# A change to a kernel

A Trainium2 kernel in Tile. Each change is traced through the code before it is run; then its result is given, and at the end why.

## The inputs

From the reference program:

~~~python
D_MODEL = 1024
BATCH = 1
SEQ = 2048
DEPTH = 1
DEC_BATCH = 8
DEC_SEQ = 1
PAST_LEN = 16384
PAGE_SIZE = 128
D_MIX = D_MODEL
C_CONV = D_MIX // 2
CONV_WIDTH = 31
DN_HEADS = 4
DN_DK = (D_MIX - C_CONV) // DN_HEADS
DN_DV = DN_DK
DN_QK = DN_HEADS * DN_DK
DN_V = DN_HEADS * DN_DV
QKV_COLS = 2 * DN_QK + DN_V
SHORT_CONV = 4
DN_CHUNK = 64
N_MEM = 256
MEM_HEADS = 4
MEM_HD = D_MODEL // MEM_HEADS
D_FF = -(-8 * D_MODEL // (3 * 256)) * 256
O_GLU_A = 0
O_GLU_B = C_CONV
O_QKV = 2 * C_CONV
O_Z = O_QKV + QKV_COLS
O_BETA = O_Z + DN_V
O_DECAY = O_BETA + DN_HEADS
IN_COLS = O_DECAY + DN_HEADS
kernel_name = 'hymba_conformer_gdn_memxattn_step'
~~~

The reference program's inputs, by name, type and shape:

~~~text
x_prompt: float32 [1, 2048, 1024]
x_sample: float32 [8, 1, 1024]
mem_prompt: float32 [1, 256, 1024]
cache_conv: float32 [1, 8, 30, 512]
state_short_conv: float32 [1, 8, 3, 1536]
state_delta: float32 [1, 8, 4, 128, 128]
cache_mem_k: float32 [1, 8, 256, 4, 256]
cache_mem_v: float32 [1, 8, 256, 4, 256]
norm_mix: float32 [1, 1024]
w_in: float32 [1, 1024, 3080]
conv_w: float32 [1, 31, 512]
conv_b: float32 [1, 512]
conv_ln_g: float32 [1, 512]
conv_ln_b: float32 [1, 512]
sc_w: float32 [1, 4, 1536]
a_log: float32 [1, 4]
dt_bias: float32 [1, 4]
dn_norm: float32 [1, 128]
w_out: float32 [1, 1024, 1024]
norm_mem_q: float32 [1, 1024]
norm_mem_kv: float32 [1, 1024]
w_mq: float32 [1, 1024, 1024]
w_mk: float32 [1, 1024, 1024]
w_mv: float32 [1, 1024, 1024]
w_mo: float32 [1, 1024, 1024]
norm_ffn: float32 [1, 1024]
w_gate: float32 [1, 1024, 2816]
w_up: float32 [1, 1024, 2816]
w_down: float32 [1, 2816, 1024]
norm_f: float32 [1024]
~~~

## The kernel

This version passes the check below. Parts that the changes do not touch are left out, as marked.

~~~python
from contextlib import ExitStack
import concourse.bass as bass
import concourse.tile as tile
from concourse import mybir
from concourse.masks import make_identity
from concourse._compat import with_exitstack
F32 = mybir.dt.float32
F32R = mybir.dt.float32r
AF = mybir.ActivationFunctionType
ALU = mybir.AluOpType
AX = mybir.AxisListType
P = 128
# ... lines 13 to 15 left out
TB = 512
# ... lines 17 to 26 left out
MH = 4
MD = 256
DFF = 2816
NF = DFF // P
# ... lines 31 to 33 left out
HALO = 32
SLACK = 2000.0
VEC = (
    ("norm_mix", KC), ("norm_mem_q", KC), ("norm_mem_kv", KC), ("norm_ffn", KC), ("conv_b", 4), ("conv_ln_g", 4),
    ("conv_ln_b", 4), ("dn_norm", 1), ("norm_f", KC),
)
PAIRS = [(b, b + 1) for b in range(0, NB, 2)]
NG = NF // 2
NW = 6
NT2 = 28
NACT = 22
DEC_A = 1
DEC_Q = (0, 13)
DEC_O = (1, 12)
# ... lines 48 to 53 stand in the diff
NPA = 5
DSL = 1000.0
NSL = 300.0
NRAW = 11
class Clock:
    def __init__(self):
        self.at = {"pe": 0.0, "act": 0.0, "dve": 0.0, "pool": 0.0, "sp": 0.0, "dma": 0.0}
        self.ready, self.used = {}, {}
        self.table = None
        self.ring, self.nbank = {}, {"mm": 3, "s": 3, "o": 1, "cv": 1}
        self.held = set()
    def when(self, aps):
        return max([self.ready.get(a.name, 0.0) for a in aps], default=0.0)
    def bank_free(self, tag):
        names, n = self.ring.get(tag, []), self.nbank[tag]
# ... lines 69 to 71 left out
        return self.used[last] + 60 if last in self.used and last not in self.held else float("inf")
    def run(self, eng, ns, ins, out, lat=70.0):
        t = max(self.at[eng], self.when(ins), self.ready.get("free " + out.name, 0.0))
        self.at[eng] = t + ns
        for a in ins:
            self.used[a.name] = max(self.used.get(a.name, 0.0), t + ns)
        self.ready[out.name] = max(self.ready.get(out.name, 0.0), t + ns + lat)
# ... lines 79 to 85 left out
class Engine:
    def __init__(self, real, name, clock):
        self.real, self.name, self.clock = real, name, clock
    def __getattr__(self, op):
        f = getattr(self.real, op)
        def call(**kw):
# ... lines 92 to 94 left out
            src = kw.get("in_", kw.get("in0"))
            n = max(elems(out), elems(src)) if src is not None else elems(out)
            if self.name == "act":
                ns = 80 + 0.86 * n + 93 * (len(ins) - 1) + (60 if kw.get("accum_out") is not None else 0)
                t = SETS.get(kw.get("func"))
# ... lines 100 to 102 left out
            elif self.name == "dve":
                fast = op in ("tensor_copy", "tensor_scalar") and src.space != bass.MemoryType.PSUM
                ptr = any(hasattr(kw.get(k), "shape") for k in ("scalar", "scalar1"))
                ns = (125 if ptr else 65) + n * (6.2 if op == "reciprocal" else 0.53 if fast else 1.05)
            else:
                ns = 300 + n * 165 if kw.get("op") == ALU.pow else 120 + n * (2.2 if op == "tensor_tensor" else 3.4)
            self.clock.run(self.name, ns, ins, out)
            if kw.get("accum_out") is not None:
                self.clock.ready[kw["accum_out"].name] = self.clock.ready[out.name]
            return r
        return call
class Sched:
# ... lines 115 to 121 left out
    def vt(self):
        return self.clock.at["pe"]
    def add(self, gen, slack=-20.0, first=False):
        lane = [gen, self.vt, gen.__name__, slack]
        self.lanes.insert(0 if first else len(self.lanes), lane)
        return lane
    def due(self, w, slack):
        if isinstance(w, tuple):
            kind, n = w
            if kind == "dve":
                return self.clock.at["dve"] <= self.vt + n
            if kind == "ps":
                return self.clock.bank_free(n) <= self.vt + 20
            return self.room[kind]() >= n
        if isinstance(w, list):
            return self.clock.when(w) + slack <= self.vt
        if callable(w):
            return w()
        return w <= self.vt
    def tick(self):
# ... lines 142 to 144 left out
        for lane in list(self.lanes):
            while lane[0] is not None and self.due(lane[1], lane[3]):
                try:
                    w = next(lane[0])
                    if isinstance(w, (int, float)):
                        w = self.vt + max(w, 1.0)
                    elif not (isinstance(w, (tuple, list)) or callable(w)):
# ... lines 152 to 159 left out
    def wait(self, until):
        while self.vt < until:
# ... lines 162 to 164 left out
            if self.vt < until:
                d = min(100.0, until - self.vt)
                self.clock.at["pe"] += d
    def until(self, cond, why):
        t0 = self.vt
        while not cond():
            assert not self.busy
            self.hook()
            self.tick()
            if not cond():
                self.clock.at["pe"] += 50.0
                if self.vt > t0 + 2e6:
                    raise RuntimeError(why)
    def finish(self, *lanes):
        for lane in lanes:
            self.until(lambda: lane[0] is None, "finish " + lane[2])
# ... lines 181 to 186 left out
def hybrid_step(ctx: ExitStack, tc: tile.TileContext, i: dict, o: list):
    nc = tc.nc
    C = Clock()
    V, A, G = Engine(nc.vector, "dve", C), Engine(nc.scalar, "act", C), Engine(nc.gpsimd, "pool", C)
    GS = nc.gpsimd
    S = Sched(C)
    def dma(out, in_, after=0.0):
        nc.sync.dma_start(out=out, in_=in_)
        n = 4
        for x in out.shape:
            n *= x
        C.at["sp"] = max(C.at["sp"] + 60, C.when([in_]), after)
        C.at["dma"] = max(C.at["dma"], C.at["sp"] + 1100) + max(n / 360.0, 60.0)
        C.ready[out.name] = max(C.ready.get(out.name, 0.0), C.at["dma"] + 1650)
        C.used[in_.name] = max(C.used.get(in_.name, 0.0), C.at["dma"])
    def mm(out, lhsT, rhs, start, stop, skip=False):
        n = elems(rhs)
        four = lhsT.dtype == F32 or n < 256
        S.wait(max(C.when([lhsT, rhs]), C.ready.get("free " + out.name, 0.0) if start else 0.0))
        nc.tensor.matmul(out, lhsT, rhs, start=start, stop=stop, skip_group_check=skip)
        C.run("pe", 3 + max(n, 64) * (4 if four else 1) / 2.4, [lhsT, rhs], out, 90.0)
    def transpose(out, in_, identity):
        S.wait(max(C.when([in_]), C.ready.get("free " + out.name, 0.0)))
        nc.tensor.transpose(out, in_, identity)
        C.run("pe", 110.0, [in_], out, 90.0)
    cst = ctx.enter_context(tc.tile_pool(name="cst", bufs=1))
    sm = ctx.enter_context(tc.tile_pool(name="sm", bufs=2))
    wpool = ctx.enter_context(tc.tile_pool(name="wpool", bufs=NW))
    rpool = ctx.enter_context(tc.tile_pool(name="rpool", bufs=NRAW))
# ... lines 216 to 219 left out
    dram = ctx.enter_context(tc.tile_pool(name="dram", bufs=1, space=bass.MemoryType.DRAM))
    W2 = 520
    uid = [0]
    def nm(s):
        uid[0] += 1
        return f"{s}_{uid[0]}"
    live = {"t2": set(), "act": set()}
    S.room = {"t2": lambda: NT2 - len(live["t2"]), "act": lambda: NACT - len(live["act"])}
    def t2(name, shape=(P, TB), dt=F32):
        n = 1
        for x in shape[1:]:
            n *= x
        t = t2pool.tile([P, W2], dt, tag="t2", name=nm(name))
        live["t2"].add(t.name)
        assert len(live["t2"]) <= NT2, sorted(live["t2"])
        v = t[: shape[0], :n]
        if len(shape) == 3:
            v = v.rearrange("p (a b) -> p a b", a=shape[1])
        return v
# ... lines 239 to 243 left out
    def drop(*tiles):
        for t in tiles:
            kind = "t2" if t.name in live["t2"] else "act"
            live[kind].remove(t.name)
    def need(kind, n):
        S.until(lambda: S.room[kind]() >= n, "need " + kind)
    def ps(name, tag="s", shape=(P, TB)):
# ... lines 251 to 253 left out
        t = psum.tile([P, 512], F32, tag=tag, name=nm(name), bufs=C.nbank[tag])
        v = t[: shape[0], :n]
        at = C.bank_free(tag)
        C.ready["free " + v.name] = 0.0 if at == float("inf") else at
        C.ring.setdefault(tag, []).append(v.name)
        if len(shape) == 3:
            v = v.rearrange("p (a b) -> p a b", a=shape[1])
        elif len(shape) == 4:
            v = v.rearrange("p (a b c) -> p a b c", a=shape[1], b=shape[2])
        return v
    def small(name, shape, tag=None, bufs=None, dt=F32):
        return sm.tile(list(shape), dt, tag=tag or name, name=nm(name), bufs=bufs)
    def const(name, shape, dt=F32):
        return cst.tile(list(shape), dt, tag=name, name=name)
# ... lines 268 to 270 left out
    x_first = [t2("xf") for _ in range(KC)]
# ... lines 272 to 275 left out
    for name, n_ in VEC:
        vcol_at[name] = rows
        rows += n_
    vcol_t = const("vcol", [P, rows])
    load_first((0,))
    dma(vcol_t, i["vec"])
    ones = const("ones", [P, P])
    GS.memset(ones, 1.0)
    ident = const("ident", [P, P])
    make_identity(nc, ident)
    ex = const("ex", [P, 13])
    GS.memset(ex[:, 0:4], 0.5)
    GS.memset(ex[:, 4:8], -1.0)
    GS.memset(ex[:, 8:13], -0.5)
    nhalf = ex[:, 8:12]
    def vcol(name, k):
        return vcol_t[:, vcol_at[name] + k : vcol_at[name] + k + 1]
    def vcols(name, n):
# ... lines 294 to 312 stand in the diff
    plan = Plan()
    def cols(w, c0):
        for half in range(2):
            plan.append((w, "c", c0, half))
    def rows_(w, r0s, c0, wd=TB):
        for r in r0s:
            plan.append((w, "r", r, c0))
    CAT = [4, 5, 6, 7, 0, 1, 2, 3]
    STEPS = ("h0", "h1", "h2", "z0", "h3", "z1", "g0", "g1", "z2", "g2", "g3", "z3")
    for pair in PAIRS:
        for st in STEPS:
            k = int(st[1])
            if st[0] == "h":
                at = [O_QKV // P + g + k for g in (H, 0, 2 * H)]
                if k == 0:
                    for half in range(2):
                        plan.extend(("w_in", "c", c0, half) for c0 in at)
# ... lines 330 to 332 left out
            elif st[0] == "z":
# ... lines 334 to 346 left out
    def square_plan(w, order, dec):
        if dec:
            for half in range(2):
                for m in range(2):
                    plan.append((w, "q", m, tuple(order[4 * half : 4 * half + 4])))
        else:
            rows_(w, order, 0)
        for m in range(2 if dec else 4, KC):
            for half in range(2):
                plan.append((w, "q", m, tuple(order[4 * half : 4 * half + 4])))
    def ffn_steps(b):
        steps = [("Q1", 0)]
        hold = HOLD if b == NB - 2 else 0
        for f in range(NF):
            if f and not early:
                steps.append(("Q1", f))
            g = NG - 2 if f == NF - 1 else f // 2 - 1 if f % 2 == 0 and 0 < f < NF - 2 else None
            if g is not None and g >= NG - hold:
                g = None
            dec = [w for w, (db, f0) in (("w_mq", DEC_Q), ("w_mo", DEC_O)) if db == b and f0 <= f < f0 + KC]
            steps += [("P5", f), ("P6", f)]
            steps += [("dec", dec[0], 2 * (f - (DEC_Q if dec[0] == "w_mq" else DEC_O)[1]) + n) for n in range(2) if dec]
            steps += [("Q2", f), ("Q3", f), ("Q7", f)]
            early = g is None and f + 1 < NF
            if early:
                steps.append(("Q1", f + 1))
            if g is not None:
                steps.append(("down", g, 0))
            steps.append(("P4", f))
            if g is not None:
                steps += [("down", g, j) for j in range(1, KC // 2)]
        if not hold and b != NB - 1:
            steps += [("down", NG - 1, j) for j in range(KC // 2)]
        return steps
    PROD = {"P5": 0, "P6": 1, "Q3": 2, "Q7": 3}
    def ffn_key(st, f):
        if st in PROD:
            return ("sums", "c", f, PROD[st])
# ... lines 385 to 412 stand in the diff
        for hp in range(2):
            rows_("wk", range(KC), hp * TB)
        square_plan("vp", list(range(KC)), False)
    out_plan(0)
    att_plan(0)
    out_plan(1)
    for b in range(NB):
        ffn_plan(b)
        if b + 1 < NB:
            att_plan(b + 1)
        if b + 2 < NB:
            out_plan(b + 2)
        elif b + 1 < NB:
# ... lines 426 to 505 stand in the diff
            self.pump()
# ... lines 507 to 513 stand in the diff
                self.split()
# ... lines 515 to 520 stand in the diff
    ws = WS()
    S.hook = ws.pump
    def tick():
        ws.pump()
        S.tick()
    def get_cols(w, c0):
        return [ws.get(w, "c", c0, half) for half in range(2)]
    def wk(wt, part, kc):
        return wt[kc // 4][:, part, (kc % 4) * P : (kc % 4 + 1) * P]
    def split_ps(src, dst_hi, dst_lo, scale=None):
        if scale is None:
            A.activation(out=dst_hi, in_=src, func=AF.Copy)
            V.tensor_tensor(out=dst_lo, in0=src, in1=dst_hi.bitcast(F32), op=ALU.subtract)
        else:
            A.activation(out=dst_hi, in_=src, func=AF.Copy, scale=scale)
            V.scalar_tensor_tensor(out=dst_lo, in0=src, scalar=scale, in1=dst_hi.bitcast(F32), op0=ALU.mult, op1=ALU.subtract)
# ... lines 537 to 542 left out
    def pm(name, shape=(P, TB), more=()):
        tags = ["mm", *more]
        if not any(c[0] is not None for c in convs):
            tags.append("cv")
        if not any(c[0] is not None for c in chains):
            tags.append("o")
        free_at = lambda: min(C.bank_free(t) for t in tags)
        if free_at() == float("inf"):
            S.until(lambda: free_at() < float("inf"), "bank")
        free = {t: max(C.bank_free(t), S.vt) for t in tags}
        return ps(name, min(tags, key=lambda t: free[t]), shape)
    def gemm_cols(name, wt, src, dec=False, ks=range(KC), free=2, first=0):
        spans = spans_of(dec) if dec else [(0, TB)]
        more = ["s"] if dec and ("late" not in src or "rsb" in src) else []
        pts = [pm(name, (P, hi - lo), more) for lo, hi in spans]
        for n_, k in enumerate(ks):
            if k not in src:
                S.until(lambda: k in src, "operand " + name)
            three(pts, wk(wt, 0, first + n_), wk(wt, 1, first + n_), src[k], spans, n_ == 0, n_ == len(ks) - 1)
# ... lines 562 to 564 left out
    def three(pts, wh, wl, x, spans, first, last, skip=False):
        for w_, part in ((wh, 0), (wh, 1), (wl, 0)):
            for pt, (lo, hi) in zip(pts, spans):
                mm(pt, w_, x[:, part, lo:hi], first and w_ is wh and part == 0, last and w_ is wl, skip)
    def square(x, n=TB):
        j = t2("sqj")[:, :n]
        A.activation(out=j, in_=x, func=AF.Square, scale=1.0 / 32.0)
        return j
    def rstd(sqs, n):
# ... lines 574 to 577 left out
        for t in range(nt):
            for k, s_ in enumerate(sqs):
# ... lines 580 to 584 left out
        G.tensor_tensor(out=r, in0=m, in1=ex[:, 8 : 8 + nt], op=ALU.pow)
        yield r
        return r
    def spread(r, n, both=False, spare=RES):
# ... lines 589 to 598 left out
        A.activation(out=rb_, in_=pb, func=AF.Copy)
# ... lines 600 to 603 left out
    def norm_raw(xs, gain, res, keep, split=True, rows_too=False, adder=None, spare=RES):
        acc = None
        for k, (ok, x) in enumerate(xs):
# ... lines 607 to 609 left out
            if split:
                yield ("act", 1)
                a = act("hT")
                split_ps(x, a[:, 0, :TB], a[:, 1, :TB], scale=None if gain is None else vcol(gain, k))
# ... lines 614 to 618 left out
            if acc is None:
                acc = j
            else:
                (adder or (G if k < KC - 1 else V)).tensor_tensor(out=acc, in0=acc, in1=j, op=ALU.add)
# ... lines 623 to 627 left out
    def norm_in(b, res, go=1):
# ... lines 629 to 631 left out
        for k in range(KC):
            while len(xs) < min(k + 4, KC):
                yield ("t2", 1 + RES)
# ... lines 635 to 642 left out
            yield ("t2", 1 + RES)
            j = square(x)
            drop(x)
            if acc is None:
                acc = j
            else:
                G.tensor_tensor(out=acc, in0=acc, in1=j, op=ALU.add)
# ... lines 650 to 653 left out
    def norm_mem(res):
        acc = None
        for j in range(KC // 2):
            yield ("t2", 2 + RES)
# ... lines 658 to 667 left out
            if acc is None:
                acc = sq
            else:
                G.tensor_tensor(out=acc, in0=acc, in1=sq, op=ALU.add)
                drop(sq)
        res["rs"] = yield from rstd([acc[:, c * NM : (c + 1) * NM] for c in range(2)], NM)
    def tiny_bcast_rsqrt(sq, n, groups, scale, eps, name):
        yield ("ps", "s")
        pc = ps(name + "c", shape=(P, 1))
        for g, s_ in enumerate(sq):
# ... lines 678 to 681 left out
        G.tensor_tensor(out=r[:n, :], in0=m[:n, :], in1=ex[:n, 8:9], op=ALU.pow)
# ... lines 683 to 697 left out
    def ride1(h, a):
        hi, lo = a[:, 0, TB : TB + DEC], a[:, 1, TB : TB + DEC]
        V.tensor_copy(out=hi, in_=h)
        V.tensor_tensor(out=lo, in0=h, in1=hi.bitcast(F32), op=ALU.subtract)
# ... lines 702 to 704 left out
    def dec_split(h, hd):
        n = h.shape[1]
        V.tensor_copy(out=hd[:, :n, 0:DEC], in_=h)
        V.tensor_tensor(out=hd[:, :n, DEC:16], in0=h, in1=hd[:, :n, 0:DEC].bitcast(F32), op=ALU.subtract)
# ... lines 709 to 727 left out
    def softplus_g(x, shape, out):
        n = shape
        def s_(name):
            return small("sp" + name, n)
# ... lines 732 to 734 left out
        A.activation(out=e, in_=nx, func=AF.Exp)
# ... lines 736 to 740 left out
        s2 = s_("s2")
# ... lines 742 to 754 left out
    def dec_mixer():
        yield ("t2", 1 + RES)
        tmp = t2("dtmp", (P, 64, DEC))
        def part(lo, n):
            return tmp[:, lo : lo + n, :]
        u = small("ud", [P, 4, DEC], bufs=1)
        A.activation(out=u, in_=pdec[:, 4:8, :], func=AF.Sigmoid)
# ... lines 762 to 764 left out
        A.activation(out=eb[:, 4:8], in_=bdd[:, 0:4], func=AF.Sigmoid)
# ... lines 766 to 788 left out
        t_ = small("cd2", [P, 4, DEC], bufs=1)
# ... lines 790 to 806 left out
        A.activation(out=c, in_=c, func=AF.Silu)
# ... lines 808 to 821 left out
        A.activation(out=qkv, in_=qkv, func=AF.Silu)
        zd = small("zd", [P, 4, DEC], bufs=1)
        A.activation(out=zd, in_=pdec[:, 20:24, :], func=AF.Silu)
# ... lines 825 to 835 left out
        A.activation(out=eb[:, 0:4], in_=eb[:, 0:4], func=AF.Exp)
# ... lines 837 to 861 left out
        vt = t2("vt", (16, TB), dt=F32R)
# ... lines 863 to 921 left out
        A.activation(out=bds, in_=pb_, func=AF.Copy)
# ... lines 923 to 925 left out
        A.activation(out=beta, in_=bd2[:, :, 0:4], func=AF.Sigmoid)
# ... lines 927 to 942 left out
        A.activation(out=neg, in_=gcol, func=AF.Exp)
        V.tensor_scalar(out=neg, in0=neg, scalar1=-1.0, scalar2=None, op0=ALU.mult)
        egl = small("egl", [P, NT, H], bufs=NB)
        A.activation(out=egl, in_=gl, func=AF.Exp)
        egt = small("egt", [P, NT, H], bufs=NB)
        A.activation(out=egt, in_=pg[:, 1, :].rearrange("p (t h) -> p t h", h=H), func=AF.Exp)
# ... lines 949 to 957 left out
        res.update(beta=beta, g=g, gcol=gcol, neg=neg, egl=egl, egt=egt)
# ... lines 959 to 965 left out
        A.activation(out=acc, in_=um_[:, 0:TB], func=AF.Identity, scale=cw[:, ct, 0:1], bias=vcol("conv_b", ct))
# ... lines 967 to 974 left out
        A.activation(out=res, in_=acc, func=AF.Copy)
# ... lines 976 to 978 left out
    def conv_block(b):
# ... lines 980 to 983 left out
        for t in range(NT):
            sl = slice(b * TB + t * P, b * TB + (t + 1) * P)
# ... lines 986 to 1021 left out
        for pt, lo, hi in pts:
# ... lines 1023 to 1025 left out
    def short_conv(pts, hT, ch, b):
        need("t2", 2)
        raw = t2("raw", (P, TB + 3))
        acc = t2("acc")
        evac(raw[:, 3:], pts, hT)
        A.activation(out=acc, in_=raw[:, 3:], func=AF.Copy, scale=scw[:, ch, 3:4])
        G.tensor_copy(out=raw[:, 0:3], in_=halo[:, ch, :])
        G.tensor_copy(out=halo[:, ch, :], in_=raw[:, TB : TB + 3])
# ... lines 1034 to 1084 left out
    def dn_front(h, b, sc, prev, out):
# ... lines 1086 to 1093 left out
        for t_, g in ((kT, H), (qT, 0), (vT, 2 * H)):
# ... lines 1095 to 1131 left out
        G.tensor_tensor(out=s12, in0=s12, in1=ex[:, 0:12], op=ALU.pow)
        brk = small("brk", [P, NT], bufs=NFR)
        G.tensor_tensor(out=brk, in0=s12[:, 4:8], in1=beta, op=ALU.mult)
        A.activation(out=du, in_=du, func=AF.Exp)
        qg = rb.rearrange("p a b -> p (a b)")
        A.activation(out=qg, in_=qg, func=AF.Exp)
        yield [vT, s12, qg]
        G.tensor_tensor(out=qg, in0=qg, in1=qT, op=ALU.mult)
# ... lines 1140 to 1181 left out
        yield lambda: prev is None or "done" in prev
        yield [Tm, lt, W]
        u1 = u1s[0]
        def left(x, s):
            return x.rearrange("p c (b e s) -> p c b e s", e=2, s=s)[:, :, :, 0, :]
        for s in LEV:
# ... lines 1188 to 1192 left out
            V.tensor_tensor(out=left(u1, s), in0=left(pu, s), in1=msk, op=ALU.mult)
            yield u1
            yield ("ps", "s")
            pu = ps("pu2", shape=(P, NT, P))
            if s == LEV[-1]:
                for c in range(NT):
                    mm(pu[0:64, c, 64:P], u1[:, c, 0:64], W[:, c, 64:P], True, True)
                V.tensor_copy(out=W[0:64, :, 64:P], in_=pu[0:64, :, 64:P])
                break
            for c in range(NT):
                mm(pu[:, c, :], W[:, c, :], u1[:, c, :], True, True)
            V.tensor_tensor(out=left(Tm, s), in0=left(pu, s), in1=left(Tm, s), op=ALU.add)
# ... lines 1205 to 1211 left out
            A.activation(out=W, in_=pt, func=AF.Copy)
            yield W
        drop(lt, Tm)
        out.update(kd=kd, vn=vn, W=W, at=at, qg=qg, kT=kT, s12=s12, brk=brk, held=held, done=True)
    def dn_chain(h, b, f, sc, prev, out):
        yield lambda: "done" in f and (prev is None or "done" in prev)
        yield lambda: (h, b) in zdone
        neg, egt = sc["neg"][:, :, h], sc["egt"][:, :, h]
        kT, kd, vn, W, at, qg, s12, brk = (f[k] for k in ("kT", "kd", "vn", "W", "at", "qg", "s12", "brk"))
        yield ("ps", "o")
        po = ps("po", tag="o", shape=(P, NT, DK))
        C.held.add(po.name)
# ... lines 1224 to 1241 left out
            Sn = sm.tile([P, DK], F32, tag=f"S{h}", name=nm("S"), bufs=2)
# ... lines 1243 to 1252 left out
        fronts.pop()
        osc = t2("osc", (P, NT, DK))
        cq = small("cq", [P, NT])
        G.tensor_scalar(out=cq, in0=s12[:, 8:12], scalar1=float(DK) ** -0.5, scalar2=None, op0=ALU.mult)
        fc = small("fc", [P, NT])
        G.tensor_tensor(out=fc, in0=cq, in1=cq, op=ALU.mult)
        G.tensor_tensor(out=fc, in0=fc, in1=m4, op=ALU.mult)
        G.tensor_scalar(out=fc, in0=fc, scalar1=1.0 / DK, scalar2=1e-6, op0=ALU.mult, op1=ALU.add)
        G.tensor_tensor(out=fc, in0=fc, in1=nhalf, op=ALU.pow)
        G.tensor_tensor(out=fc, in0=fc, in1=cq, op=ALU.mult)
        yield fc
        V.tensor_tensor(out=osc, in0=po, in1=bc(fc, 2, [P, NT, DK]), op=ALU.mult)
        C.held.remove(po.name)
        out["done"] = True
        yield ("t2", 1 + RES)
# ... lines 1268 to 1282 left out
    def mem_t(kv, hf, mt, res):
# ... lines 1284 to 1294 left out
        for hh in range(2):
            a = res[2 * hf + hh]
            hi, lo = (a[:, l, :TB].rearrange("p (c m) -> p c m", c=2)[:, :, mt * P : (mt + 1) * P] for l in range(2))
            split_ps(pt[:, 2 * hh : 2 * hh + 2, :], hi, lo)
        res["n"] = res.get("n", 0) + 1
    kv_done, act_keep, fronts = [], [0], []
    xt_ = {}
    def load_x(b, cat=None):
        xs = []
        yield lambda: cat is None or len(cat) == KC
        for k in range(KC):
            yield ("t2", 1 + RES)
# ... lines 1307 to 1309 left out
    def cat_prep(b, res):
        order = [4, 5, 6, 7, 0, 1, 2, 3]
        for kc in order:
# ... lines 1313 to 1322 left out
            A.activation(out=a[:, 0, :TB], in_=c, func=AF.Copy)
            V.tensor_tensor(out=a[:, 1, :TB], in0=c, in1=a[:, 0, :TB].bitcast(F32), op=ALU.subtract)
            drop(c)
            if b == 0:
                yield lambda: ldm[0] is None
# ... lines 1328 to 1330 left out
    S.add(norm_raw([(0, lambda k=k: x_first[k]) for k in range(KC)], "norm_mix", hT, False, rows_too=True, adder=V), 300.0)
    ws.limit = 3
    ws.pump()
    load_first((1, 2, 3))
    ws.limit = 6
    ws.pump()
    load_first((4, 5, 6, 7))
    ws.limit = len(plan.raws)
# ... lines 1339 to 1363 left out
    A.activation(out=nea, in_=nea, func=AF.Exp)
    V.tensor_scalar(out=nea, in0=nea, scalar1=-1.0, scalar2=None, op0=ALU.mult)
    wbd = const("wbd", [P, KC, 16], F32R)
    A.activation(out=wbd[:, :, 0:8], in_=wraw, func=AF.Copy)
    V.tensor_tensor(out=wbd[:, :, 8:16], in0=wraw, in1=wbd[:, :, 0:8].bitcast(F32), op=ALU.subtract)
    drop(wraw)
    halo = const("halo", [P, 12, 3])
    GS.memset(halo, 0.0)
    Sst = {}
    for h in range(H):
        Sst[h] = sm.tile([P, DK], F32, tag=f"S{h}", name=nm("S"), bufs=2)
        GS.memset(Sst[h], 0.0)
    uT = [dram.tile([P, HALO + SEQ], F32, tag=f"uT{k}", name=f"uT{k}") for k in range(4)]
    cvT = dram.tile([4, P, SEQ], F32, tag="cvT", name="cvT")
    catc = dram.tile([4, P, SEQ], F32, tag="catc", name="catc")
    catT = [catc[k] for k in range(4)] + [dram.tile([P, SEQ], F32, tag=f"catT{k}", name=f"catT{k}") for k in range(4, 8)]
    qkvd = {(ch, b): dram.tile([P, TB], F32, tag=f"q{ch}_{b}", name=f"q{ch}_{b}") for ch in range(12) for b in range(NB)}
# ... lines 1381 to 1387 stand in the diff
    zl = [dram.tile([32, 2064], F32, tag=f"zl{k}", name=f"zl{k}") for k in range(NZ)]
    zw = [dram.tile([32, 2064], F32, tag=f"zw{k}", name=f"zw{k}") for k in range(NZ)]
    zt_ = [dram.tile([32, 2064], F32, tag=f"zt{k}", name=f"zt{k}") for k in range(NZ)]
    qdd = dram.tile([DEC, D], F32, tag="qdd", name="qdd")
    zt = t2("zt", (P, 516))
    GS.memset(zt, 0.0)
    for k in range(4):
        dma(uT[k][:, 0:HALO], zt[:, 0:HALO])
    for k in range(NZ):
        for z in (zw[k], zt_[k]):
            dma(z.rearrange("a b -> (a b)").rearrange("(p x) -> p x", p=P), zt)
    drop(zt)
    u1s = [const("u1", [P, NT, P])]
# ... lines 1401 to 1404 left out
    def before(d, b, h):
        return d.get((b - 1, h) if b % 2 else (b + 1, h - 1) if h else (b - 1, H - 1))
    def first_items(items, hT):
        pts = [ps("hd", tag="mm") for _ in items]
        wts = [[], [], []]
        for half in range(2):
            for n_, (_, c0, _) in enumerate(items):
                wts[n_].append(ws.get("w_in", "c", c0, half))
            for kc in range(4 * half, 4 * half + 4):
                S.until(lambda: kc in hT, "first norm")
                for n_, pt in enumerate(pts):
                    three([pt], wk(wts[n_], 0, kc), wk(wts[n_], 1, kc), hT[kc], [(0, TB)], kc == 0, kc == KC - 1)
                    tick()
        for pt, (_, _, then) in zip(pts, items):
# ... lines 1419 to 1438 left out
    def glub_then(k):
        def then(b, pts, dp):
# ... lines 1441 to 1444 left out
            evac(sg, pts, hTs[b], AF.Sigmoid)
            G.tensor_tensor(out=sg, in0=sg, in1=hTs[b]["rsb"], op=ALU.mult)
        return then
    def glua_then(k):
        def then(b, pts, dp):
            if b == DEC_A:
                V.tensor_copy(out=pdec[:, k, :], in_=dp)
            sg = sgs_.pop(b)
            for pt, lo, hi in pts:
                V.tensor_tensor(out=sg[:, lo:hi], in0=pt, in1=sg[:, lo:hi], op=ALU.mult)
            dma(uT[k][:, HALO + b * TB : HALO + (b + 1) * TB], sg)
            udone.add((k, b))
            if b == NB - 1:
                S.add(conv_tail(k, sg))
# ... lines 1459 to 1464 stand in the diff
        if pair[0] == 0:
            hTs[1] = {"late": True}
            S.add(norm_in(1, hTs[1], lambda: KC - 1 in hT), NSL, True)
        for st in STEPS:
            if st == STEPS[-KA]:
                act_keep[0] = NACT
            if st == STEPS[1]:
                act_keep[0] = 0
            if st == STEPS[-NAHEAD] and pair != PAIRS[-1]:
                nxt = (pair[0] + 2, pair[1] + 2)
                hTs.update((b, {"late": True}) for b in nxt)
                S.add(chain_of(*[norm_in(b, hTs[b]) for b in nxt]), NSL, True)
            k = int(st[1])
            if st[0] == "h":
                items = [("hd", O_QKV // P + g + k, q_then(g + k)) for g in (H, 0, 2 * H)]
            elif st[0] == "z":
# ... lines 1481 to 1483 left out
            if st == "h0":
                if pair[0] == 0:
                    wts = first_items(items, hT)
                else:
                    wts = [[], [], []]
                    for half in range(2):
                        for n_, (_, c0, _) in enumerate(items):
                            wts[n_].append(ws.get("w_in", "c", c0, half))
                for b in pair[pair[0] == 0 :]:
                    if b == DEC_A:
                        S.until(lambda: hdn_ready and KC - 1 in hTs[b], "decode norm")
                        dec_ride(hdn, hTs[b])
                    for wt, (name, c0, then) in zip(wts, items):
                        then(b, *gemm_cols(name, wt, hTs[b], b == DEC_A, free=2 if b == pair[1] else 0))
                for b in pair:
                    S.add(scalars(b, hTs[b], scs_[b]), SLACK)
                    convs.append(S.add(conv_block(b), SLACK))
            elif st == STEPS[-2]:
                late = [(get_cols("w_in", it[1]), it) for it in items]
            elif st == STEPS[-1]:
# ... lines 1504 to 1513 left out
            if st[0] == "h":
                for b in pair:
                    S.add(dn_front(k, b, scs_[b], before(fr_, b, k), fr_[b, k]), SLACK)
                    chains.append(S.add(dn_chain(k, b, fr_[b, k], scs_[b], before(ch_, b, k), ch_[b, k]), SLACK))
            if st == "g0" and pair == PAIRS[-1]:
                mT = {}
                S.add(norm_mem(mT), NSL, True)
        if DEC_A in pair:
            ldm = S.add(dec_mixer(), SLACK)
        for b in pair:
            S.until(lambda: "beta" in scs_[b], "scalars")
# ... lines 1525 to 1529 left out
    S.until(lambda: KC - 1 in mT, "mem norm")
    kvT = [{}, {}]
    for wi, w in enumerate(("w_mk", "w_mv")):
        for hf in range(2):
            pts = [ps("mkv", tag="mm") for mt in range(2)]
            for kc in range(KC):
                wt = ws.get(w, "r", kc, hf * TB)
# ... lines 1537 to 1543 left out
            for mt in range(2):
                need("t2", 2)
                kv = t2("kv")
                S.until(lambda: "rs" in mT, "mem norm")
                A.activation(out=kv, in_=pts[mt], func=AF.Copy, scale=mT["rs"][:, mt : mt + 1])
                dst = o[5 + wi][0, 0].rearrange("m h e -> m (h e)")
                dma(dst[mt * P : (mt + 1) * P, hf * TB : (hf + 1) * TB], kv)
                S.add(mem_t(kv, hf, mt, kvT[wi]), SLACK)
    drop(*[mT["tile", j] for j in range(KC // 2)])
    ws.pool_lo = None
    def joined(dst, rows, c0, pt, scale=None):
        need("t2", 1)
        y = t2("jn")
        if scale is None:
            A.activation(out=y, in_=pt, func=AF.Copy)
        else:
            A.activation(out=y, in_=pt, func=AF.Copy, scale=scale)
        dma(dst[0, rows * P : (rows + 1) * P, c0 : c0 + TB], y)
        drop(y)
    S.until(lambda: kvT[0].get("n") == 4, "keys")
    for dh in range(2):
        for hp in range(2):
            wts = [ws.get("w_mqT", "r", e, dh * TB) for e in range(4 * hp, 4 * hp + 4)]
            for k in range(4):
# ... lines 1568 to 1574 left out
                joined(wsrc["wk"], 4 * dh + k, hp * TB, pt, vcol("norm_mem_q", 4 * dh + k))
            ws.free(4)
    drop(*[kvT[0][h] for h in range(MH)])
    S.until(lambda: kvT[1].get("n") == 4, "values")
    for h in range(MH):
        for dh in range(2):
            wts = [ws.get("w_mo", "r", 2 * h + c, dh * TB) for c in range(2)]
            for mc in range(2):
# ... lines 1583 to 1590 left out
                joined(wsrc["vp"], 2 * h + mc, dh * TB, pt)
# ... lines 1592 to 1594 left out
    def add_x(xs, m, pts, dp):
        for pt, lo, hi in pts:
            V.tensor_tensor(out=xs[m][:, lo:hi], in0=pt, in1=xs[m][:, lo:hi], op=ALU.add)
        if dp is not None:
            V.tensor_tensor(out=xd[:, m, :], in0=dp, in1=xd[:, m, :], op=ALU.add)
    def square_gemm(w, src, order, xs, done, dec, apart):
# ... lines 1601 to 1603 left out
        def others():
            own = all(kc in src for kc in order) and xs()
            return (["s"] if own else []) + (["cv", "o"] if own or apart() else [])
        for m in range(n0):
            if m == n0 - 1:
                S.until(lambda: any(C.bank_free(t) < 1e12 for t in ("mm", *others())), "fourth bank")
            pts.append([pm("rg", (P, hi - lo), others() if len(spans) * m + k > 2 else []) for k, (lo, hi) in enumerate(spans)])
        for n_, kc in enumerate(order):
            if not dec:
                wt = ws.get(w, "r", kc, 0)
            elif n_ % 4 == 0:
                wts = [ws.get(w, "q", m, tuple(order[n_ : n_ + 4])) for m in range(n0)]
            S.until(lambda: kc in src, "operand " + w)
            for m in range(n0):
                t_, at = (wts[m], n_ % 4) if dec else (wt, m)
                wh, wl = t_[:, 0, at * P : (at + 1) * P], t_[:, 1, at * P : (at + 1) * P]
                three(pts[m], wh, wl, src[kc], spans, n_ == 0, n_ == KC - 1)
                if n_ == KC - 1:
                    S.until(lambda: xs(), "x")
                    add_x(xs(), m, *parts(pts[m], dec))
                    done.add(m)
# ... lines 1625 to 1627 left out
            elif n_ % 4 == 3:
                ws.free(n0)
        for m in range(n0, KC):
            wt = [ws.get(w, "q", m, tuple(order[4 * half : 4 * half + 4])) for half in range(2)]
            add_x(xs(), m, *gemm_cols("rg", wt, src, dec, order))
            done.add(m)
        drop(*[src[kc] for kc in order])
# ... lines 1635 to 1637 left out
    def dec_row(w, n, hd, then, at=[]):
        hf, kc = n // KC, n % KC
        if kc == 0:
            S.until(lambda: not any(c[0] is not None for c in convs) and C.bank_free("cv") < 1e12, "bank")
            at[:] = [ps("dr", "cv", (16, TB))]
        wt = ws.get(w, "r", kc, hf * TB)
# ... lines 1644 to 1647 left out
        if kc == KC - 1:
            need("t2", 1)
            r = t2("dr", (16, TB))
            A.activation(out=r, in_=at[0], func=AF.Copy)
# ... lines 1652 to 1671 left out
    def dec_attend():
# ... lines 1673 to 1676 left out
        for b in range(DEC):
            for hf in range(2):
                yield ("t2", 3 + RES)
# ... lines 1680 to 1704 left out
        A.activation(out=pe, in_=psc, func=AF.Exp, scale=1.0 / 16.0, bias=mx, accum_out=sd)
# ... lines 1706 to 1714 left out
        for mc in range(2):
            GS.memset(pbs[mc].bitcast(F32), 0.0)
            src = pp[:, mc, :].rearrange("p (b h) -> p b h", h=MH)
            for l in range(2):
                first = pbs[mc][:, 0:504].rearrange("p (b x) -> p b x", x=72)
                last = pbs[mc][:, 504:512].unsqueeze(1)
                for v, sv in ((first, src[:, 0:7, :]), (last, src[:, 7:8, :])):
                    hi = v[:, :, 0:MH]
# ... lines 1723 to 1727 left out
        for hf in range(2):
            yield ("ps", "o")
            po = ps("podd", tag="o", shape=(64, TB))
            for b in range(DEC):
                for mc in range(2):
                    yield ("t2", 3 + RES)
                    vt, vh, vl = t2("vtd"), t2("vth", dt=F32R), t2("vtl", dt=F32R)
# ... lines 1735 to 1790 left out
    def norm_res(xs, done, gain, res, rows_too, split=True):
# ... lines 1792 to 1904 left out
    def ffn_norm(b, done, op):
# ... lines 1906 to 1910 left out
        def parts_of(a, src, lo=None):
            hi, lo = a[:, 0, : src.shape[1]], a[:, 1, : src.shape[1]]
            A.activation(out=hi, in_=src, func=AF.Copy)
            V.tensor_tensor(out=lo, in0=src, in1=hi.bitcast(F32), op=ALU.subtract)
        for k in range(4):
# ... lines 1916 to 1927 left out
            ts = [t2("tt", (P, 520)) for _ in range(2)]
# ... lines 1929 to 1936 left out
            for name, src in (("x0", x0a), ("x1", x1[:, : 2 * w]), ("t12", ts[0][:, : 2 * w]), ("t34", ts[1][:, : 2 * w])):
# ... lines 1938 to 1940 left out
                    op["tiles"].append(a)
                if name == "x0":
# ... lines 1943 to 1947 left out
                    hi, lo = (a[:, l, at : at + w] for l in range(2))
# ... lines 1949 to 1958 left out
    def ffn(b, op, go_on):
# ... lines 1960 to 2009 left out
                    drop(*op["tiles"])
# ... lines 2011 to 2018 left out
        def add_half(m, pts):
            for n_, pt in enumerate(pts):
                lo, hi = n_ * TB // 2, (n_ + 1) * TB // 2
# ... lines 2022 to 2098 left out
    ops = {b: {"tiles": []} for b in range(NB)}
# ... lines 2100 to 2102 left out
    def output(b):
        done = set()
# ... lines 2105 to 2117 left out
        ws.pool_lo, ws.ahead = "near", 8
        rest = ffn(b, ops[b], go[b])
        ws.pool_lo, ws.ahead = False, 4
# ... lines 2121 to 2181 left out
~~~

## The check

Each version is built for the chip and then run in the instruction-level simulator with its race detector on. The run must end, and the outputs must be finite and agree with the reference within bounds. A version can fail by a data race, a semaphore race, a deadlock, NaN or inf, wrong values, a read of memory that it has not written, or a refusal by the build. The simulator fills memory that was never written with NaN and refuses most reads of bytes that still belong to an earlier tile. Tile gives a tile its slot at its first write; tiles of one tag take their slots in the order in which the code first writes them, while other ready work may be reordered; a deadlock over slots is found when the kernel is built.

## Change 1, to the kernel above

~~~diff
--- before.py
+++ after.py
@@ -48,6 +48,7 @@
 DEC_F = 2
 HOLD = 3
 RES = 5
+SUMS_AT, SUMS_GAP, SPARE = 40000.0, 5000.0, 2
 NAHEAD = 3
 NFR = 3
 KA = 5
@@ -294,19 +295,12 @@
         return vcol_t[:, vcol_at[name] : vcol_at[name] + n]
     class Plan(list):
         def __init__(self):
-            self.raws, self.raw_of, self.uses = [], [], []
-        def raw(self, *what):
-            self.raws.append(what)
-            self.uses.append(0)
-            if what[0] == "sum":
-                for k in what[1:3]:
-                    self.uses[k] += 1
-            return len(self.raws) - 1
-        def append(self, key, raw=None):
+            self.raws, self.raw_of = [], []
+        def append(self, key):
             super().append(key)
-            raw = self.raw("dma", *key) if raw is None else raw
-            self.raw_of.append(raw)
-            self.uses[raw] += 1
+            self.raw_of.append(len(self.raws))
+            if key[0] != "sums":
+                self.raws.append(key)
         def extend(self, keys):
             for key in keys:
                 self.append(key)
@@ -385,28 +379,13 @@
         w, half = {"Q1": ("w_gate", 0), "Q2": ("w_gate", 1), "P4": ("w_up", 1)}[st]
         return (w, "c", f, half)
     def ffn_plan(b):
-        at = {}
         for st, f, *j in ffn_steps(b):
             if st == "down":
                 plan.append(("w_down", "d", f, j[0]))
             elif st == "dec":
                 plan.append((f, "r", j[0] % KC, j[0] // KC * TB))
-            elif b:
+            else:
                 plan.append(ffn_key(st, f))
-            else:
-                if st == "Q1":
-                    plan.append(ffn_key(st, f))
-                    at["Q1", f] = plan.raw_of[-1]
-                    continue
-                if st == "P5":
-                    u1, u0 = (plan.raw("dma", "w_up", "c", f, half) for half in (1, 0))
-                    g0, g1 = at["Q1", f], plan.raw("dma", "w_gate", "c", f, 1)
-                    s1 = plan.raw("sum", u0, u1, f, 0)
-                    s2 = plan.raw("sum", s1, g0, f, 1)
-                    at = {**at, "Q2": g1, "P4": u1, "P5": s1, "P6": s2}
-                    at["Q3"] = plan.raw("sum", g1, s2, f, 2)
-                    at["Q7"] = plan.raw("sum", g0, u0, f, 3)
-                plan.append(ffn_key(st, f), at[st])
     def out_plan(b):
         square_plan("w_out", CAT, b == 0)
     def att_plan(b):
@@ -426,80 +405,70 @@
             plan.extend(("w_down", "d", g, j) for g in range(NG - HOLD, NG) for j in range(KC // 2))
     plan.extend(("w_down", "d", NG - 1, j) for j in range(KC // 2))
     wsrc = dict(i)
+    summed = set()
     class WS:
         def __init__(self):
             self.ld = self.sp = self.gt = self.fr = 0
-            self.raw, self.done, self.tiles = {}, {}, {}
+            self.raw, self.done, self.tiles, self.ends = {}, {}, {}, {}
+            self.cut = 0
             self.limit = len(plan.raws)
-            self.left = list(plan.uses)
             self.pool_lo = True
             self.ahead = 4
         def may_load(self, far=None):
             j = self.ld
-            if j >= self.limit or (j >= NRAW and self.left[j - NRAW]):
+            if j >= self.limit or j >= self.cut + NRAW:
                 return False
-            if far is None:
-                if self.sp < len(plan) and j >= plan.raw_of[self.sp] + self.ahead:
-                    return False
-                return plan.raws[j][0] == "dma" or C.when([self.raw[k] for k in plan.raws[j][1:3]]) <= S.vt
-            return True
-        def used(self, k):
-            self.left[k] -= 1
-            self.done[k] = max(self.done.get(k, 0.0), C.used[self.raw[k].name])
-            if not self.left[k]:
-                del self.raw[k]
+            return far is not None or self.sp >= len(plan) or j < plan.raw_of[self.sp] + self.ahead
         def engine(self, pool_ns=1300.0):
             return G if C.at["pool"] < S.vt + pool_ns else V
         def load(self):
             j = self.ld
-            how, *what = plan.raws[j]
+            w, kind, a, b_ = plan.raws[j]
             r = rpool.tile([P, TB], F32, tag="raw", name=nm("raw"))
             fr = self.done.get(j - NRAW, 0.0)
-            if how == "sum":
-                x, y, f, k = what
-                self.engine(2600.0).tensor_tensor(out=r, in0=self.raw[x], in1=self.raw[y], op=ALU.add)
-                dma(wsrc["sums"][f, k], r)
-                self.used(x)
-                self.used(y)
+            src = wsrc[w]
+            if kind in "cd":
+                dma(r, src[a, b_], fr)
+            elif kind == "q":
+                k0 = b_[0]
+                src = src[0, k0 * P : (k0 + 4) * P, a * P : (a + 1) * P].rearrange("(k p) c -> p k c", p=P)
+                dma(r.rearrange("p (k c) -> p k c", k=4), src, fr)
             else:
-                w, kind, a, b_ = what
-                src = wsrc[w]
-                if kind in "cd":
-                    dma(r, src[a, b_], fr)
-                elif kind == "q":
-                    k0 = b_[0]
-                    src = src[0, k0 * P : (k0 + 4) * P, a * P : (a + 1) * P].rearrange("(k p) c -> p k c", p=P)
-                    dma(r.rearrange("p (k c) -> p k c", k=4), src, fr)
-                else:
-                    dma(r, src[0, a * P : (a + 1) * P, b_ : b_ + TB], fr)
+                dma(r, src[0, a * P : (a + 1) * P, b_ : b_ + TB], fr)
             self.raw[j] = r
             self.ld += 1
         def split(self):
             j = self.sp
-            k = plan.raw_of[j]
-            r = self.raw[k]
             t = wpool.tile([P, 2, TB], F32R, tag="w", name=nm("w"))
-            A.activation(out=t[:, 0, :], in_=r, func=AF.Copy)
+            self.tiles[j] = t
+            self.sp += 1
+            if plan[j][0] == "sums":
+                _, _, f, k = plan[j]
+                dma(t.bitcast(F32), wsrc["sums"][f, k], self.ends.get(j - NW, 0.0))
+                return
+            r = self.raw.pop(plan.raw_of[j])
             if self.pool_lo == "near":
                 eng = self.engine()
             elif self.pool_lo is None:
                 eng = G if max(C.at["pool"], S.vt) + 600 < max(C.at["dve"], S.vt) else V
             else:
                 eng = G if (self.pool_lo or any(c[0] is not None for c in convs)) and j > 9 else V
+            A.activation(out=t[:, 0, :], in_=r, func=AF.Copy)
             eng.tensor_tensor(out=t[:, 1, :], in0=r, in1=t[:, 0, :].bitcast(F32), op=ALU.subtract)
-            self.tiles[j] = t
-            self.sp += 1
-            self.used(k)
+            self.done[plan.raw_of[j]] = C.used[r.name]
+            self.cut += 1
         def pump(self):
             while self.may_load():
                 self.load()
-            while (
-                self.sp < len(plan) and plan.raw_of[self.sp] < self.ld and self.sp < self.fr + NW
-                and C.when([self.raw[plan.raw_of[self.sp]]]) <= S.vt
-            ):
+            while self.sp < len(plan) and self.sp < self.fr + NW and self.ready():
                 self.split()
                 while self.may_load():
                     self.load()
+        def ready(self):
+            if plan[self.sp][0] == "sums":
+                return plan[self.sp][2:] in summed
+            k = plan.raw_of[self.sp]
+            return k < self.ld and C.when([self.raw[k]]) <= S.vt
         def get(self, *key):
             j = self.gt
             assert plan[j] == key, (plan[j], key)
@@ -507,7 +476,9 @@
             if self.sp <= j and self.sp >= self.fr + NW:
                 S.until(lambda: self.sp < self.fr + NW, "weight slots")
             while self.sp <= j:
-                while self.ld <= plan.raw_of[self.sp]:
+                if plan[self.sp][0] == "sums":
+                    S.until(self.ready, "sums")
+                while plan[self.sp][0] != "sums" and self.ld <= plan.raw_of[self.sp]:
                     assert self.may_load(True), "raw slots"
                     self.load()
                 assert self.sp < self.fr + NW, "weight slots"
@@ -515,6 +486,7 @@
             self.gt += 1
             return self.tiles.pop(j)
         def free(self, n):
+            self.ends.update((self.fr + k, S.vt) for k in range(n))
             self.fr += n
             self.pump()
     convs, chains = [], []
@@ -1381,7 +1353,7 @@
     zd = {(h, b): dram.tile([P, TB], F32, tag=f"z{h}_{b}", name=f"z{h}_{b}") for h in range(H) for b in range(NB)}
     udone, cat_done, sdone, zdone = set(), set(), set(), set()
     wsrc["wk"] = dram.tile([1, D, D], F32, tag="wk", name="wk")
-    wsrc["sums"] = dram.tile([NF, 4, P, TB], F32, tag="sums", name="sums")
+    wsrc["sums"] = dram.tile([NF, 4, P, 2, TB], F32, tag="sums", name="sums")
     wsrc["vp"] = dram.tile([1, D, D], F32, tag="vp", name="vp")
     gcd = [dram.tile([NT, H, P], F32, tag=f"gcd{k}", name=f"gcd{k}") for k in range(NB)]
     NZ = 3
@@ -1459,6 +1431,28 @@
             else:
                 drop(sg)
         return then
+    def sums():
+        yield SUMS_AT
+        for f in range(NF):
+            yield ("t2", 6 + SPARE)
+            u1, u0, g0, g1 = ts = [t2("sw") for _ in range(4)]
+            hi, lo = (t2(n_, dt=F32R) for n_ in ("sh", "sl"))
+            for t_, (w, half) in zip(ts, (("w_up", 1), ("w_up", 0), ("w_gate", 0), ("w_gate", 1))):
+                dma(t_, i[w][f, half])
+            for k, out, x, y in ((0, u1, u0, u1), (3, u0, g0, u0), (1, g0, u1, g0), (2, g1, g1, g0)):
+                yield [x, y]
+                G.tensor_tensor(out=out, in0=x, in1=y, op=ALU.add)
+                yield out
+                A.activation(out=hi, in_=out, func=AF.Copy)
+                yield hi
+                G.tensor_tensor(out=lo, in0=out, in1=hi.bitcast(F32), op=ALU.subtract)
+                yield lo
+                for l, part in enumerate((hi, lo)):
+                    dma(wsrc["sums"][f, k][:, l], part.bitcast(F32))
+                summed.add((f, k))
+            drop(hi, lo, *ts)
+            yield SUMS_GAP
+    S.add(sums(), SLACK)
     hTs = {0: hT}
     scs_ = {b: {} for b in range(NB)}
     for pair in PAIRS:
~~~

### Trace

1. The diff, hunk by hunk.
 - Constants: `SUMS_AT, SUMS_GAP, SPARE = 40000.0, 5000.0, 2`.
 - `Plan`: the use counts and "sum" raws go. A "sums" key adds no raw.
 - `ffn_plan`: block 0 takes the same `ffn_key` keys as the other blocks.
 - `WS`: `cut` counts split raws and bounds the ring of tag "raw" (11 slots). `split` fills a "w" tile (6 slots) by DMA for a "sums" key. `ready` and `ends` are new.
 - `get` and `free`: a wait for "sums", and times for `ends`.
 - `wsrc["sums"]`: shape [22, 4, 128, 2, 512] instead of [22, 4, 128, 512].
 - `sums()`: a new lane with six "t2" tiles per f. It uses the Pool and Scalar engines and the sync queue. No PSUM bank and no hand-written semaphore changes.

2. Algebra. The removed code had index 0 = u0+u1, index 1 = that + g0, index 2 = g1 + index 1, index 3 = g0+u0. The loads give u1 = `w_up` half 1, u0 = `w_up` half 0, g0 = `w_gate` half 0, g1 = `w_gate` half 1. New order for one f:
 - k=0 overwrites u1 with u0+u1.
 - k=3 overwrites u0 with g0+u0. Here g0 is still original, and u0 has already served k=0.
 - k=1 overwrites g0 with u1+g0 = u0+u1+g0.
 - k=2 overwrites g1 with g1+g0, the right total.
 The order of operands matches `PROD`: P5→0, P6→1, Q3→2, Q7→3. Every f repeats this with fresh tiles, so f=0, f=11 and f=21 behave alike.

3. Do the halves match what `split` made? Before, ACT wrote `t[:, 0, :]` as F32R from the raw, and `t[:, 1, :]` was raw minus high. Now `hi` is an ACT Copy to F32R, and `lo` is `out` minus `hi.bitcast(F32)`, written as F32R by Pool. The old `split` could also use G for such a subtraction with an F32R output. The source, the result and the scratch are all in SBUF, so Pool's lack of a PSUM port does not matter.

4. Shapes and dtypes of the DMAs. `wsrc["sums"][f, k][:, l]` is [128, 512], and `part.bitcast(F32)` is [128, 512] of the 520-wide slot. The reload `dma(t.bitcast(F32), wsrc["sums"][f, k], ...)` is [128, 2, 512] on both sides. The DMA page says that a float32r destination always casts and that a cast needs GpSimd. Both ends here are F32, so the sync queue does not cast. The bits that arrive are those the engines rounded. The passing kernel also fills an F32R tile through a view, `GS.memset(pbs[mc].bitcast(F32), 0.0)`, which shows only that a memset through such a view is accepted, and says nothing of a DMA.

5. Can the reload run before the bytes land? `ready` for a "sums" key returns `plan[self.sp][2:] in summed`. For ("sums","c",f,3) the slice is (f,3). `summed.add((f, k))` stands after both DMA calls, so the reads are traced after both writes. The Trainium skill (DMA: Bandwidth & Descriptors) says that one queue does not order a dependent DMA, and that the first one's completion must be waited for. The DRAM buffer is a tile of the pool `dram`, so the read-after-write edge comes from the tracked accesses and carries that wait. All 22×4×2 halves are written once and never rewritten, so blocks 1 to 3 may read them again.

6. Reuse of `hi` and `lo` inside one f. The second ACT write to `hi` follows a DMA that may still read it. Nothing in the lane waits for that DMA, and `yield [x, y]` covers only the clock model. The tile is the same tracked tile, so the write waits for its readers. The in-place sums behave likewise: k=3 overwrites u0 after k=0 read it, on the same tracked tile. No hazard is left open.

7. Raw ring. Raws are now consumed once, in order: `self.raw.pop(plan.raw_of[j])`, then `self.cut += 1`. With cut=0, loads 0..10 pass `j >= self.cut + NRAW` and load 11 is refused until raw 0 is split. A "sums" key records `len(self.raws)`, the next raw's index, and this only feeds the `ahead` test. In `get`, the assertion `may_load(True)` needs ld < cut+11; when ld <= raw_of[sp], all earlier raws are split, so ld == cut and it holds. The early `limit` values of 3 and 6 count raws as before: the first plan keys are plain ones.

8. Weight ring. `pump` requires `self.sp < self.fr + NW`, and `get` asserts it, so the tile six keys earlier has been freed before the new one is traced. The DMA into the slot waits for the matmuls that read it. Those matmuls depend only on earlier trace entries, so no cycle follows.

9. Could `S.until(self.ready, "sums")` overshoot? `ready` looks at the current `self.sp`. If a lane's matmul inside `tick` called `pump` just after the sums lane published, `sp` would move past j. The wait would then test j+1, and the following `split` would take one extra key, or hit "weight slots" if the ring were full. This needs the sums to be late. The part of `S.wait` that would pump is left out.

10. Are the sums late? One product costs three waits of about 2000 slack plus two Pool ops of 120+512·2.2 = 1246 and an ACT op of about 520, so roughly 9 µs. With four products, a load and the 5 µs gap, one f takes about 47 µs. Starting at 40 µs, f=0 is done near 90 µs and f=21 near 1.1 ms, without stalls. Block 0's FFN comes after both mixer pairs: 24 column tiles × 4 blocks × 24 matmuls × 0.216 µs is about 500 µs for the projection alone, with delta-rule, memory and fold matmuls on top. The FFN then uses each f over many µs. The margin at f=0 is large; at f=21 it is thinner and not countable exactly.

11. Room in "t2". `yield ("t2", 6 + SPARE)` needs 8 free of 28 and leaves 2, while many other lanes leave `RES` = 5. Main code such as `need("t2", 2)` in `short_conv` or `need("t2", 1)` in `joined` still fits, or ticks until it does. `osc = t2("osc", ...)` has no visible guard, and `vt` in `dec_mixer` neither; their surroundings are left out. The sums lane, once it holds its six, waits only for data and time, so it always reaches `drop(hi, lo, *ts)`. A permanent cycle does not arise from it. The assertion `len(live["t2"]) <= NT2` remains the open risk.

12. Slots at the scheduler: live tiles never exceed 28 in code order, and a tag's first writes keep that order. `hi` and `lo` being written after the four loads only shortens their real life. SBUF tags and shapes are unchanged; the DRAM buffer grows to about 46 MB against 24 GiB.

13. Weighing. No certain fault was found. The riskiest new access is the reload DMA from `wsrc["sums"]` into a "w" tile; it is closed by `return plan[self.sp][2:] in summed` together with the tracked DRAM tile. What remains possible is a build-time assertion, over "t2" room or after a late "sums" wait. The forecast is that the version should pass.

Verdict before the run: it passes the check (chance of passing: 80 in 100).

### Result

The version passed the check.

## Why change 1 passed

A near version produced NaN or inf:

~~~text
NonfiniteError: sums_244 has 131072 nan elements, 100%
~~~

From that version to this one:

~~~diff
--- before.py
+++ after.py
@@ -49,5 +49,5 @@
 HOLD = 3
 RES = 5
-SUMS_AT, SUMS_GAP = 40000.0, 10000.0
+SUMS_AT, SUMS_GAP, SPARE = 40000.0, 5000.0, 2
 NAHEAD = 3
 NFR = 3
@@ -406,4 +406,5 @@
     plan.extend(("w_down", "d", NG - 1, j) for j in range(KC // 2))
     wsrc = dict(i)
+    summed = set()
     class WS:
         def __init__(self):
@@ -466,5 +467,5 @@
         def ready(self):
             if plan[self.sp][0] == "sums":
-                return True
+                return plan[self.sp][2:] in summed
             k = plan.raw_of[self.sp]
             return k < self.ld and C.when([self.raw[k]]) <= S.vt
@@ -476,4 +477,6 @@
                 S.until(lambda: self.sp < self.fr + NW, "weight slots")
             while self.sp <= j:
+                if plan[self.sp][0] == "sums":
+                    S.until(self.ready, "sums")
                 while plan[self.sp][0] != "sums" and self.ld <= plan.raw_of[self.sp]:
                     assert self.may_load(True), "raw slots"
@@ -1432,6 +1435,7 @@
         yield SUMS_AT
         for f in range(NF):
-            yield ("t2", 6 + RES)
+            yield ("t2", 6 + SPARE)
             u1, u0, g0, g1 = ts = [t2("sw") for _ in range(4)]
+            hi, lo = (t2(n_, dt=F32R) for n_ in ("sh", "sl"))
             for t_, (w, half) in zip(ts, (("w_up", 1), ("w_up", 0), ("w_gate", 0), ("w_gate", 1))):
                 dma(t_, i[w][f, half])
@@ -1439,6 +1443,4 @@
                 yield [x, y]
                 G.tensor_tensor(out=out, in0=x, in1=y, op=ALU.add)
-                yield ("t2", 2 + RES)
-                hi, lo = (t2(n_, dt=F32R) for n_ in ("sh", "sl"))
                 yield out
                 A.activation(out=hi, in_=out, func=AF.Copy)
@@ -1448,6 +1450,6 @@
                 for l, part in enumerate((hi, lo)):
                     dma(wsrc["sums"][f, k][:, l], part.bitcast(F32))
-                drop(hi, lo)
-            drop(*ts)
+                summed.add((f, k))
+            drop(hi, lo, *ts)
             yield SUMS_GAP
     S.add(sums(), SLACK)
~~~

The split sums now reach the weight tiles through DRAM. `split` fills a "w" tile by a DMA from `wsrc["sums"][f, k]`, and the `sums()` lane writes those bytes at its own pace.

The risk is order in the trace. Tile tracks dependences from the accesses as they are issued, so a read traced before any write of its slice has no producer to wait for. The line that keeps it right is `return plan[self.sp][2:] in summed`. The entry is added by `summed.add((f, k))`, after both DMAs of the product, one for each `l`. On the path where `get` needs the key at once, `S.until(self.ready, "sums")` ticks the lanes until the product is published.

The near version had `return True` there and no wait in `get`. Its message is `sums_244 has 131072 nan elements, 100%`. One slice is 128 × 2 × 512 = 131072 elements, so a whole slice was read with neither half written. The simulator fills unwritten memory with NaN. Which f and k were read is not named. Likely `pump` or `get` ran the reload as soon as a weight slot was free.

The rule comes from the tracked accesses described for Tile and from the message. The DMA page adds that a dependent DMA must wait for the first one's completion; the queue alone does not order them.

On a chip. No chip run of this version is shown, and a pass in the simulator leaves that open.

The trace in hindsight. The forecast was right. Step 5 decided it: it ties the test on `summed` to the two writes that precede `summed.add`, and the near version, which lacked that test, read a slice that nothing had written. Its gap, its "t2" room and its handling of `hi` and `lo` differed too, but none of these orders the reload after the writes. The result settles the open doubts of steps 9, 10 and 11 for this build: no assertion over raw, weight or "t2" slots fired, and no wait for "sums" failed. It does not show how near either came. Step 9 rested on the left-out part of `S.wait`, and step 11 on the left-out lines around `osc` and `vt`. Step 10's timing is an estimate from the cost model in the code, with delta-rule and memory work not counted.

To carry over. When a buffer in DRAM is filled by one lane and reloaded by another, check that the reload cannot be traced until every write of that slice has been traced. A free destination slot says nothing about the source.
